# A change to a kernel

A Trainium2 kernel in raw Bass. Each change is traced through the code before it is run; then its result is given, and at the end why.

## The inputs

From the reference program:

~~~python
D_MODEL = 2048
BATCH = 1
SEQ = 256
DEPTH = 1
DEC_BATCH = 8
DEC_SEQ = 1
PAST_LEN = 2048
PAGE_SIZE = 128
D_MIX = D_MODEL
D_HGRN = D_MIX // 2
HGRN_DK = 128
HGRN_DV = 128
HGRN_HEADS = D_HGRN // HGRN_DV
D_FORGET = HGRN_HEADS * HGRN_DK
D_POOL = D_MIX - D_HGRN
POOL_WINDOWS = (2, 4, 8, 16)
N_POOL = len(POOL_WINDOWS)
D_PG = D_POOL // N_POOL
POOL_BUF = max(POOL_WINDOWS) - 1
D_IN = 2 * D_FORGET + 2 * D_HGRN + D_POOL
D_FF = -(-(8 * D_MODEL) // (3 * 256)) * 256
PLE_DIM = 256
CHUNK = 16
EPS = 1e-6
kernel_name = "hymba_hgrn2_multiscale_pool_decoder"
_drawn_inputs = setup_inputs
def setup_inputs(seed: int = 0) -> dict:
    key = jax.random.key(seed)
    ks = jax.random.split(key, 20)
    f32 = jnp.float32
    def nrm(k, shape, scale):
        return jax.random.normal(k, shape, f32) * scale
    def gain(k, shape):
        return 1.0 + 0.02 * jax.random.normal(k, shape, f32)
    return {
        'x_prompt': nrm(ks[0], (BATCH, SEQ, D_MODEL), 1.0),
        'x_sample': nrm(ks[1], (DEC_BATCH, DEC_SEQ, D_MODEL), 1.0),
        'state_hgrn': nrm(ks[2], (DEPTH, DEC_BATCH, HGRN_HEADS, HGRN_DK, HGRN_DV), 0.5),
        'state_pool': nrm(ks[3], (DEPTH, DEC_BATCH, POOL_BUF, D_POOL), 1.0),
        'p_prompt': nrm(ks[4], (DEPTH, BATCH, SEQ, PLE_DIM), 1.0),
        'p_sample': nrm(ks[5], (DEPTH, DEC_BATCH, DEC_SEQ, PLE_DIM), 1.0),
        'g_mix': gain(ks[6], (DEPTH, D_MODEL)),
        'w_in': nrm(ks[7], (DEPTH, D_MODEL, D_IN), D_MODEL ** -0.5),
        'lb_logits': nrm(ks[8], (DEPTH, D_FORGET), 0.5),
        'g_head': gain(ks[9], (DEPTH, HGRN_DV)),
        'w_pool': nrm(ks[10], (DEPTH, N_POOL, D_PG, D_PG), D_PG ** -0.5),
        'pool_scale': gain(ks[11], (DEPTH, D_POOL)),
        'w_out': nrm(ks[12], (DEPTH, D_MIX, D_MODEL), D_MIX ** -0.5),
        'g_ffn': gain(ks[13], (DEPTH, D_MODEL)),
        'w_gate_up': nrm(ks[14], (DEPTH, D_MODEL, 2 * D_FF), D_MODEL ** -0.5),
        'w_down': nrm(ks[15], (DEPTH, D_FF, D_MODEL), D_FF ** -0.5),
        'w_ple': nrm(ks[16], (DEPTH, PLE_DIM, D_MODEL), PLE_DIM ** -0.5),
        'g_ple': gain(ks[17], (DEPTH, D_MODEL)),
        'w_ple_gate': nrm(ks[18], (DEPTH, D_MODEL, D_MODEL), D_MODEL ** -0.5),
        'g_final': gain(ks[19], (D_MODEL,)),
    }
def setup_inputs(seed=0):
    import zlib
    import numpy as np
    out = dict(_drawn_inputs(seed))
    spreads = {}
    factors = {'g_head': 7.106, 'pool_scale': 5.444, 'g_ffn': 4.746, 'g_ple': 7.438, 'g_final': 2.91}
    for name, (base, spread) in spreads.items():
        noise = np.random.default_rng([zlib.crc32(name.encode()), seed]).standard_normal(out[name].shape)
        drawn = base * np.exp(spread * noise) if base else spread * noise
        out[name] = __import__('jax').numpy.asarray(drawn.astype(out[name].dtype))
    for name, factor in factors.items():
        out[name] = (out[name] * factor).astype(out[name].dtype)
    return out
~~~

## The kernel

This version passes the check below. Parts that the changes do not touch are left out, as marked.

~~~python
from contextlib import ExitStack
import numpy as np
import concourse.bass as bass
from concourse import mybir
ALU = mybir.AluOpType
ACT = mybir.ActivationFunctionType
F32 = mybir.dt.float32
F16 = mybir.dt.float16
U8 = mybir.dt.uint8
P = 128
D = 2048
KT = D // P
# ... lines 13 to 25 left out
LEVELS = 8
COLS = 512
BLOCK_KT = 2
TPG = COLS // P
# ... lines 30 to 43 left out
VEC_AT = {}
# ... lines 45 to 94 left out
for _ in range(OUT_GROUPS - 1):
    S_OUT_O.append(Stage(S_OUT_O[-1] if S_OUT_O else S_IN, 1, 4))
S_POOL = Stage(S_OUT_O[-1], 1, 2, closed=True)
S_OUT_O.append(Stage(S_POOL, 1, 4))
for _ in range(OUT_GROUPS):
    S_OUT_P.append(Stage(S_OUT_P[-1] if S_OUT_P else S_OUT_O[-1], 1, 4))
# ... lines 101 to 109 left out
IN_HALF = (0, 0, 0, 1, 1, 1, 0, 1, 0, 1)
IN_GATED = (0, 1, 3, 4, 6, 7)
# ... lines 112 to 180 left out
MASKS = P + 2 * (P - 2)
# ... lines 182 to 187 left out
def build(nc, io):
    with ExitStack() as ctx:
# ... lines 190 to 226 left out
        masks_f = big[:, 5 * D:5 * D + MASKS]
# ... lines 228 to 253 left out
        ident = sb("ident", [P, P])
        ones = sb("ones", [P, P])
        ident16 = sb("ident16", [P, P], F16)
        masks = sb("masks", [P, MASKS], U8)
# ... lines 258 to 295 left out
        id_in, c_in, v_in, p_in, buf_in = sem("id_in"), sem("c_in"), sem("v_in"), sem("p_in"), sem("buf_in")
# ... lines 297 to 301 left out
        x_blk_in, masks_ready, x_ready = sem("x_blk_in"), sem("masks_ready"), sem("x_ready")
# ... lines 303 to 329 left out
        w_in, w_out, w_ple, w_down, w_gate = (rows(io[n]) for n in ("w_in", "w_out", "w_ple", "w_down", "w_ple_gate"))
        w_gu = io["w_gate_up"].rearrange("o (k p) (s n) -> p (o k) s n", p=P, s=2)
        w_pool = io["w_pool"].rearrange("o g (k p) n -> p (o g) k n", p=P)
        block = ctx.enter_context(nc.Block())
        @block.sync
        def _(sp):
# ... lines 336 to 341 left out
                    dst = dst.rearrange("p (k s n) -> p k s n", k=BLOCK_KT, s=2)
                    for half in range(2):
                        sp.dma_start(dst[:, :, half, :], src[:, :, half, :]).then_inc(landed[s], 16)
                    return
                if len(src.shape) == 3:
                    dst = dst.rearrange("p (k n) -> p k n", k=src.shape[1])
                elif len(src.shape) == 4:
                    dst = dst.rearrange("p (g k n) -> p g k n", g=src.shape[1], k=src.shape[2])
                sp.dma_start(dst, src).then_inc(landed[s], 16)
            def std(w):
                return lambda i, j: w[:, 2 * j:2 * j + 2, bass.ds(i * COLS, COLS)]
            def one_tile(w):
                return lambda i, j: w[:, 8 * (j % 2):8 * (j % 2) + 8, (i * TPG + j // 2) * P:(i * TPG + j // 2 + 1) * P]
            def gate_up(i, j):
                return w_gu[:, 2 * j:2 * j + 2, :, bass.ds(i * 256, 256)]
            sp.dma_start(x_tok[:, 0, :], io["x_prompt"][0, 0:P, :]).then_inc(x_in[0], 16)
            sp.dma_start(x_tok[:, 1, :], io["x_prompt"][0, P:SEQ, :]).then_inc(x_in[1], 16)
            for i in range(S_IN.groups):
                for j in range(8):
                    load(S_IN, i, j, std(w_in)(IN_COLS[i], j), first=i == 0 and j < RAW_SLOTS)
            for i, st in enumerate(S_OUT_O):
                if i == OUT_GROUPS - 1:
                    for j in range(2):
                        load(S_POOL, 0, j, w_pool[:, 2 * j:2 * j + 2, :, :])
                for j in range(4):
                    load(st, 0, j, std(w_out)(i, j))
            for i, st in enumerate(S_OUT_P):
                for j in range(4):
                    load(st, 0, j, std(w_out)(i, 4 + j))
            for j in range(4):
                load(S_PLE, 0, j, w_ple[:, :, j * COLS:(j + 1) * COLS])
            with sp.Fori(0, S_FFN.groups) as i:
                for j in range(8):
                    load(S_FFN, i, j, gate_up(i, j))
            with sp.Fori(0, S_DOWN.groups) as i:
                for j in range(S_DOWN.bpg):
                    load(S_DOWN, i, j, std(w_down)(i, j))
            for j in range(8):
                load(S_GATE, 0, j, std(w_gate)(0, j))
            with sp.Fori(1, S_GATE.groups - 1) as i:
                for j in range(8):
                    load(S_GATE, i, j, std(w_gate)(i, j))
            for j in range(8):
                load(S_GATE, S_GATE.groups - 1, j, one_tile(w_gate)(S_GATE.groups - 1, j))
            for n, cols in enumerate((slice(0, Y_CUT), slice(Y_CUT, D))):
                sp.wait_ge(y_scaled_dve, n + 1)
                if n == 1:
                    sp.wait_ge(drained["dve"], drain_of("yp_3_0")[1])
                sp.dma_start(io["y_prompt"][0, 0:P, cols], y_tok[:, 0, cols]).then_inc(stored, 16)
            sp.wait_ge(y_scaled_dve, 3)
            sp.wait_ge(drained["act"], drain_of("yq_3")[1])
            sp.dma_start(io["y_sample"][:, 0, :].rearrange("b (c d) -> b c d", c=4), y_smp.rearrange("b (c d) -> b c d", c=4))\
                .then_inc(stored, 16)
            sp.wait_ge(stored, 16 * 5)
            sp.wait_ge(buf_stored, 16 * 3)
            sp.wait_ge(sf_out, 16 * QUADS)
            sp.wait_ge(state_out[0], 16 * PAIRS)
            sp.wait_ge(state_out[1], 16 * PAIRS)
        @block.gpsimd
        def _(pool):
            def load_state(h):
                pool.dma_start(state[:, h % 2, :, :], io["state_hgrn"][0, :, h, :, :].rearrange("b d v -> d b v"))\
                    .then_inc(state_in[h % 2], 16)
            for name, n in VEC_ROWS:
                at = VEC_AT[name][0]
                src = io[name].rearrange("a (k p) -> (a k) p", p=P) if name != "g_final" else \
# ... lines 408 to 414 stand in the diff
            pool.dma_start(ple_smp, io["p_sample"][0, :, 0, :]).then_inc(p_in, 16)
            pool.wait_ge(lo_done, 8)
            load_state(0)
            load_state(1)
            pool.wait_ge(drained["dve"], drain_of(f"n1_{KT - 1}")[1])
            pool.dma_start(buf_tok, io["state_pool"][0].rearrange("b j c -> (b j) c")).then_inc(buf_in, 16)
            pool.dma_start(io["new_pool_sample"][0, :, 0:POOL_BUF - 1, :], io["state_pool"][0, :, 1:POOL_BUF, :])\
                .then_inc(buf_stored, 16)
            nc.gpsimd.memset(scores[:, 0:2], 0.0)
            nc.gpsimd.memset(kv_wide[0], 0.0)
            for n in range(2):
                last = nc.gpsimd.memset(win[n][:, :, 0:WPAD], 0.0)
            last.then_inc(zero_ready, 1)
            pool.wait_ge(masks_ready, 1)
            def x_blocks(ns):
                for n in ns:
                    m, q = n // 4, n % 4
                    pool.wait_ge(lo_done, X_LOAD_AT + AHEAD + 2 * n // 3)
                    src = io["x_prompt"][0, 32 * m:32 * m + 32, :].rearrange("r (k q f) -> r k q f", q=4, f=32)
                    pool.dma_start(x_blk[32 * q:32 * q + 32, :, 32 * m:32 * m + 32], src[:, :, q, :]).then_inc(x_blk_in, 16)
            x_blocks(range(X_FIRST))
            for p in range(PAIRS):
                for h in (2 * p, 2 * p + 1):
                    pool.wait_ge(drained["dve"], drain_of(f"ou_{p}_3")[1])
                    pool.dma_start(io["new_hgrn_sample"][0, :, h, :, :].rearrange("b d v -> d b v"),
                                   state[:, h % 2, :, :]).then_inc(state_out[h % 2], 16)
                if p == 0:
                    x_blocks(range(X_FIRST, 4 * (SEQ // 32)))
                if p + 1 < PAIRS:
                    for h in (2 * p + 2, 2 * p + 3):
                        pool.wait_ge(s_lo_ready, h - 1)
                        pool.wait_ge(state_out[h % 2], 16 * (p + 1))
                        load_state(h)
                if p == 1:
                    pool.wait_ge(job_done, job_value("sb"))
                    nc.gpsimd.memset(kv_wide[1], 0.0).then_inc(zero_ready, 1)
            pool.wait_ge(drained["act"], drain_of("ut_1")[1])
            pool.dma_start(io["new_pool_prompt"][0, 0, :, :], u_last[0:POOL_BUF, :]).then_inc(buf_stored, 16)
            pool.dma_start(io["new_pool_sample"][0, :, POOL_BUF - 1, :], u_last[POOL_BUF:, :]).then_inc(buf_stored, 16)
            for k in range(1, KT, 2):
                pool.wait_ge(n_hi_ready, KT + k + 1)
                pool.wait_ge(xn_ready, X_SCALED + k + 1)
                nc.gpsimd.tensor_tensor(n_lo[:, k, :], ntmp(k), n_hi[:, k, :], ALU.subtract).then_inc(n_odd, 1)
        @block.scalar
        def _(act):
            def split(st, i, j):
                act.wait_ge(landed[st.raw_slot(j)], 16 * st.landed(i, j))
                b = st.block(i, j)
                if not (isinstance(b, int) and b < HL_SLOTS):
                    act.wait_ge(used, b - st.hl_before(i, j) + 1)
                nc.scalar.activation(hi[:, st.hl_slot(j), :], raw[:, st.raw_slot(j), :], ACT.Copy,
                                     scale=WSCALE).then_inc(hi_done, 1)
            def gates(st, i, ns, c, j=0, reuse=False):
                for n in ns:
                    if reuse:
                        act.wait_ge(acc_free, st.tile(i, n) - (TPG - 1))
                    wait_tile(act, st, i, n, j)
                    if st is S_IN and IN_KIND[i] == "f":
                        head, tail, smp = pieces(gate_t[:, n, :])
                        nc.scalar.activation(head, acc[:, n, 0:P], ACT.Sigmoid, scale=c)
                        nc.scalar.activation(backwards(tail), acc[:, n, P:SEQ], ACT.Sigmoid, scale=c)
                        nc.scalar.activation(smp, acc[:, n, SEQ:TOK], ACT.Sigmoid, scale=c).then_inc(gate_ready, 1)
                        continue
                    nc.scalar.activation(gate_t[:, n, :], acc[:, n, 0:TOK], ACT.Sigmoid, scale=c).then_inc(gate_ready, 1)
            def group(st, i, evac, nxt=None, between=None, done=AHEAD, late=0):
                for j in range(done, st.bpg):
# ... lines 481 to 494 left out
            act.dma_start(ident[:], io["c_ident"]).then_inc(id_in, 16)
            act.dma_start(x_smp, io["x_sample"][:, 0, :]).then_inc(x_in[2], 16)
# ... lines 497 to 545 left out
            def pack_keys(c, l):
                if l == 0:
                    act.wait_ge(acc_free, TPG * (3 * c + 2))
                    if c:
                        wait_job(f"lv_{c - 1}_{LEVELS - 2}")
# ... lines 551 to 559 left out
            def quad_part(c, r):
# ... lines 561 to 587 left out
                elif r == 22:
# ... lines 589 to 594 left out
                    act.dma_start(io["new_hgrn_prompt"][0, 0, 4 * c:4 * c + 4].rearrange("h d v -> d h v"), s_final[:])\
# ... lines 596 to 706 left out
            for n, cols in enumerate((slice(0, Y_CUT), slice(Y_CUT, Y_LATE))):
# ... lines 708 to 715 left out
                act.dma_start(io["y_prompt"][0, P:SEQ, cols], y_tok[:, 1, cols]).then_inc(stored, 16)
# ... lines 717 to 719 left out
        def _(dve):
            links = [0]
            stt, ts, tt = nc.vector.scalar_tensor_tensor, nc.vector.tensor_scalar, nc.vector.tensor_tensor
            def link(ins):
                if isinstance(ins, str):
                    dve.wait_ge(drained["dve"], drain_of(ins)[1])
                    return
                links[0] += 1
                ins.then_inc(chain, 1)
                dve.wait_ge(chain, links[0])
# ... lines 730 to 746 left out
            def newton(r, v, tmp):
                link(stt(tmp, r, -0.5, r, ALU.mult, ALU.mult))
                link(tt(tmp, tmp, v, ALU.mult))
                return stt(r, tmp, 1.5, r, ALU.add, ALU.mult)
            def token_rstd(name, n):
                ts(ss[:, 0:2], bank(name)[:, 0:2], 1.0 / D, EPS, ALU.mult, ALU.add)
                link(drain(ts(ss[0:NSAMP, 2:3], bank(name)[0:NSAMP, 2:3], 1.0 / D, EPS, ALU.mult, ALU.add), name))
# ... lines 754 to 756 left out
            def rstd_row(name, n):
                link(drain(ts(h_sq, bank(name)[:, 0:TOK], 1.0 / D, EPS, ALU.mult, ALU.add), name))
                nc.vector.reciprocal(rstd_bc, h_sq).then_inc(mean_ready, 1)
                dve.wait_ge(rstd_ready, n)
                return newton(rstd_bc, h_sq, tg32[:, 0, :])
            def drain(ins, name):
                ins.then_inc(drained["dve"], 1)
                return name
            def bank(name):
                return wrk[:, JOB[name] % JOB_BANKS, :]
            nc.vector.memset(idle16, 0.0).then_inc(idle_ready, 1)
            nc.vector.memset(ones[:], 1.0)
            nc.vector.memset(ss[:], 1.0)
            nc.vector.memset(ss10, 1.0).then_inc(const_ready, 1)
            dve.wait_ge(const_ready, 1)
            def half_squares(a):
                dve.wait_ge(x_in[a], 16)
                x = x_tok[:, a, HALF_D:]
                link(nc.vector.tensor_tensor_reduce(junk[:, HALF_D:], x, x, 1.0, 0.0, ALU.mult, ALU.add, sq_dve[:, a:a + 1]))
            half_squares(0)
            wait_job("xs")
            x_s = h_all[:, :, SEQ:TOK]
            link(drain(nc.vector.tensor_copy(x_s, bank("xs")[:, 0:KT * NSAMP].rearrange("p (k b) -> p k b", b=NSAMP)), "xs"))
            link(tt(xs_sq, x_s, x_s, ALU.mult))
            nc.vector.reduce_sum(xs_ssq, xs_sq.rearrange("p k b -> p b k"), axis=mybir.AxisListType.X).then_inc(xq_ready, 1)
            half_squares(1)
            wait_job("xq")
            drain(ts(ss10[:, 2:], bank("xq")[:, 0:NSAMP], 1.0 / D, EPS, ALU.mult, ALU.add), "xq")
            dve.wait_ge(sq_ready, 2)
            link(tt(ss10[:, 0:2], sq_act, sq_dve, ALU.add))
            link(ts(ss10[:, 0:2], ss10[:, 0:2], 1.0 / D, EPS, ALU.mult, ALU.add))
            dve.wait_ge(drained["dve"], drain_of("xq")[1])
            nc.vector.reciprocal(rs10, ss10).then_inc(mean_ready, 1)
            wait_job("vec")
            drain(nc.vector.tensor_copy(vec[:], bank("vec")[:, 0:NVEC]), "vec")
            dve.wait_ge(drained["dve"], drain_of("vec")[1])
            def v(name):
                at, n = VEC_AT[name]
                return vec[:, at:at + n]
            ts(gm8[:], v("g_mix"), NSCALE, None, ALU.mult).then_inc(const_ready, 1)
            dve.wait_ge(const_ready, 2)
            link(tt(xs_n, x_s, gm8[:].unsqueeze(2).to_broadcast([P, KT, NSAMP]), ALU.mult))
            dve.wait_ge(rstd_ready, 1)
            newton(rs10, ss10, nt10).then_inc(rs0_ready, 1)
            dve.wait_ge(rs0_ready, 1)
            def x_scaled(a, c):
                cols = slice(c * COLS, (c + 1) * COLS)
                ts(xn_tok[:, a, cols], x_tok[:, a, cols], rs10[:, a:a + 1], None, ALU.mult).then_inc(xn_ready, 1)
            def vectors():
                ts(gf8[:], v("g_ffn"), NSCALE, None, ALU.mult)
                ts(gh8[:], v("g_head"), NSCALE, None, ALU.mult)
                ts(ps8[:], v("pool_scale"), NSCALE * C_N, None, ALU.mult)
                tt(lbt[:, 0, :], v("lb_logits"), v("lb_logits"), ALU.subtract).then_inc(const_ready, 1)
            x_scaled(0, 0)
            tt(xs_n, xs_n, rs10[:, 2:].unsqueeze(1).to_broadcast([P, KT, NSAMP]), ALU.mult).then_inc(xs_ready, 1)
            split(S_IN, 0, 0)
            dve.wait_ge(ns_hi, 1)
            tt(n_lo[:, :, SEQ:TOK], xs_n, n_hi[:, :, SEQ:TOK], ALU.subtract).then_inc(ns_ready, 1)
            for k in range(KT):
                if k in EARLY_SPLITS:
                    split(S_IN, 0, EARLY_SPLITS.index(k) + 1)
                if k in (1, 3, 5):
                    x_scaled(0, k // 2 + 1)
                if k == VEC_K:
                    vectors()
                dve.wait_ge(n_hi_ready, k + 1)
                drain(stt(n_lo[:, k, 0:SEQ], bank(f"n1_{k}")[:, 0:SEQ], gm8[:, k:k + 1], n_hi[:, k, 0:SEQ],
# ... lines 824 to 832 stand in the diff
                link(ts(lbt[:, 3, :], lbt[:, 0, :], -1.0, 1.0, ALU.mult, ALU.add))
                link(ts(nomlb[:], lbt[:, 3, :], -1.0, None, ALU.mult))
            def ple_tokens():
                for k in range(2):
                    wait_job(f"pt_{k}")
                    link(ts(pt_hi[:, k, :], bank(f"pt_{k}")[:, 0:TOK], NSCALE, None, ALU.mult))
                    drain(stt(pt_lo[:, k, :], bank(f"pt_{k}")[:, 0:TOK], NSCALE, pt_hi[:, k, :],
                              ALU.mult, ALU.subtract), f"pt_{k}")
            def one(x, i, n=0):
                return x[:, bass.ds(i * TPG + n, 1)]
            def tile_of(x, i, n):
                return one(x, i, n).rearrange("p a t -> p (a t)")
            def evict_in(i):
                if i not in IN_GATED:
                    return
                gate0, at = IN_GATED.index(i) * TPG, TPG * IN_HALF[i]
                for n in range(TPG):
                    dve.wait_ge(gate_ready, gate0 + n + 1)
                    k = at + n
                    if IN_KIND[i] == "f":
                        ts(f_all[:, k, :], gate_t[:, n, :], lbt[:, 3, k:k + 1], lbt[:, 0, k:k + 1], ALU.mult, ALU.add)
                        ts(k_all[:, k, :], gate_t[:, n, :], nomlb[:, k:k + 1], lbt[:, 3, k:k + 1], ALU.mult, ALU.add)\
                            .then_inc(acc_free, 1)
                    elif IN_KIND[i] == "q":
                        head, tail, smp = pieces(q_all[:, k, :])
                        for dst, src, gate in zip((head, backwards(tail), smp), pieces(acc[:, n, :]), pieces(gate_t[:, n, :])):
                            last = stt(dst, src, C_N * QSCALE, gate, ALU.mult, ALU.mult)
                        last.then_inc(acc_free, 1)
                    else:
                        stt(sg_all[:, k, :], acc[:, n, 0:TOK], C_N, gate_t[:, n, :], ALU.mult, ALU.mult).then_inc(acc_free, 1)
            def halves(x, l):
                return x.rearrange("p h (n s k) -> p h n s k", s=2, k=1 << l)
            def level(c, l):
                hs, size = slice(4 * c, 4 * c + 4), 1 << l
                q, k, f = (halves(x[:, hs, 0:SEQ], l) for x in (q_all, k_all, f_all))
                wait_job(f"lv_{c}_{l}" if l < LEVELS - 1 else f"cr_{c}")
                dve.wait_ge(tot_ready, 7 * c + l)
                if l == LEVELS - 1:
                    shape = [P, 4, 1, size]
                    tt(k[:, :, :, 0], k[:, :, :, 0], f[:, :, :, 1, 0:1].to_broadcast(shape), ALU.mult).then_inc(lev_ready, 1)
                    return
                n = P // (2 * size)
                shape = [P, 4, n, size]
                for x, first in ((q, 1), (k, 0)):
                    for a in range(2):
                        at, own, other = slice(a * n, (a + 1) * n), first ^ a, 1 - (first ^ a)
                        last = tt(x[:, :, at, own], x[:, :, at, own], f[:, :, at, other, 0:1].to_broadcast(shape), ALU.mult)
                    last.then_inc(lev_ready, 1)
            def level_total(c, l):
                f = halves(f_all[:, 4 * c:4 * c + 4, 0:SEQ], l)
                dve.wait_ge(lev_ready, 16 * c + 2 * l + 3)
                tt(f[:, :, :, 0, 0], f[:, :, :, 0, 0], f[:, :, :, 1, 0], ALU.mult).then_inc(tot_ready, 1)
            def pair_states(p, bs):
                for h in range(2):
                    dve.wait_ge(state_in[h], 16 * (p + 1))
                for bb in bs:
                    name = f"ou_{p}_{bb}"
                    wait_job(name)
                    for n in range(4):
                        h, b = n // 2, 4 * (n % 2) + bb
                        s = state[:, h, b, :]
                        last = stt(s, s, f_all[:, 2 * p + h, SEQ + b:SEQ + b + 1], bank(name)[:, n * P:(n + 1) * P],
                                   ALU.mult, ALU.add)
                    drain(last, name)
            def sample_halves(c):
                hs, wide = slice(4 * c, 4 * c + 4), kv_wide[c]
# ... lines 899 to 901 left out
                link(ts(q16[:, hs, :, 0], q_s, Q_UP, None, ALU.mult))
# ... lines 903 to 906 left out
                link(nc.vector.tensor_copy(wide[1][:, :, :, 0:4:2], src[1]))
                tt(wide[0][:, :, :, 2:4], src[0], wide[0][:, :, :, 0:2], ALU.subtract)
                tt(wide[1][:, :, :, 1:4:2], src[1], wide[1][:, :, :, 0:4:2], ALU.subtract).then_inc(kv4_ready, 1)
            def take_diagonal(c):
# ... lines 911 to 914 left out
                for a in range(2):
                    wait_job(f"dg_{c}_{a}")
                    drain(nc.vector.copy_predicated(scores[:, a], masks[:, 0:P].unsqueeze(1).to_broadcast([P, 4, P]),
                                                    bank(f"dg_{c}_{a}").rearrange("p (h t) -> p h t", h=4)), f"dg_{c}_{a}")
            def take_scores(c, l):
# ... lines 920 to 922 left out
                if l == LEVELS - 2:
# ... lines 924 to 928 left out
                for a in range(2):
                    at = P + 2 * (P - (P >> l)) + a * n
                    mask = masks[:, at:at + n].unsqueeze(2)
# ... lines 932 to 950 left out
            def sample_rest(p, r):
# ... lines 952 to 957 left out
                elif r == 10:
# ... lines 959 to 961 left out
                    link(nc.vector.tensor_copy(o_smp[:, hs, :], parts[:, :, :, 1]))
                    drain(tt(o_smp[:, hs, :], o_smp[:, hs, :], parts[:, :, :, 0], ALU.add), f"os_{p}")
            def window(g):
# ... lines 965 to 970 left out
                link(tt(dst[:, :, WPAD + 1:], u[:, :, 1:SEQ], u[:, :, 0:SEQ - 1], ALU.add))
                m, n = 2, 1
                while m < w:
                    last, dst = dst, win[n % 2]
                    link(tt(dst[:, :, WPAD:], last[:, :, WPAD:], last[:, :, WPAD - m:WPAD - m + SEQ], ALU.add))
                    m, n = 2 * m, n + 1
                link(stt(dst[:, :, WPAD:WPAD + 16], dst[:, :, WPAD:WPAD + 16], float(w),
                         rcnt[:, g, :].unsqueeze(1).to_broadcast([P, 2, 16]), ALU.mult, ALU.mult))
                stt(u, dst[:, :, WPAD:], 1.0 / w, u, ALU.mult, ALU.subtract).then_inc(pool_ready, 1)
            def sample_windows():
                wait_job("ut_1")
                u_s = u_all[:, :, SEQ:TOK]
                link(tt(sb_sum[:], sb_sum[:], u_s, ALU.add))
# ... lines 984 to 1002 left out
            def sample_mix(c):
                hs = slice(4 * c, 4 * c + 4)
                link(stt(o_smp[:, hs], o_smp[:, hs], gh8[:, 0:1], sg_all[:, hs, SEQ:TOK], ALU.mult, ALU.mult))
                link(nc.vector.tensor_copy(m_hi[:, hs, SEQ:TOK], o_smp[:, hs]))
# ... lines 1007 to 1023 left out
            for b in range(MIX_END):
# ... lines 1025 to 1060 left out
                if b == RMS_AT:
                    dve.wait_ge(drained["act"], drain_of(f"o_{PAIRS - 1}")[1])
                    link(ts(ss_o[:], ss_o[:], 1.0 / P, EPS, ALU.mult, ALU.add))
                    nc.vector.reciprocal(rs_o[:], ss_o[:]).then_inc(mean_ready, 1)
                if b == ROOT_AT + 1:
                    dve.wait_ge(rstd_ready, 3)
                    link(newton(rs_o[:], ss_o[:], rt[:].rearrange("p (h a) -> p h a", a=2)))
# ... lines 1068 to 1070 left out
                if b == SAMPLE_ROOT_AT + 1:
                    dve.wait_ge(rstd_ready, 4)
                    link(newton(o_sq[:], o_ms[:], gate_t[:, 0, 0:HEADS * NSAMP].rearrange("p (h b) -> p h b", b=NSAMP)))
                    link(tt(o_smp[:], o_smp[:], o_sq[:], ALU.mult))
# ... lines 1075 to 1086 left out
                if b == OSS_AT:
                    wait_job("oss")
                    link(drain(ts(o_ms[:], bank("oss")[:, 0:64].rearrange("p (h b) -> p h b", b=NSAMP), 1.0 / P,
# ... lines 1090 to 1106 left out
            for a in range(2):
                ts(diag[:, a * P:(a + 1) * P], ident[:], rs[:, a:a + 1], None, ALU.mult)
            ts(diag_smp, ident[0:NSAMP, 0:NSAMP], rs[0:NSAMP, 2:3], None, ALU.mult).then_inc(diag_ready, 1)
# ... lines 1110 to 1193 left out
            at, n = VEC_AT["g_ple"]
            g_ple = vec[:, at:at + n]
# ... lines 1196 to 1228 left out
            link(drain(ts(ssp[0:NSAMP, 2:3], bank("ya")[0:NSAMP, 2:3], 1.0 / D, EPS, ALU.mult, ALU.add), "ya"))
# ... lines 1230 to 1232 left out
            link(drain(stt(ss[0:NSAMP, 2:3], bank("ys")[0:NSAMP, 2:3], 1.0 / D, ssp[0:NSAMP, 2:3], ALU.mult, ALU.add), "ys"))
# ... lines 1234 to 1243 left out
        def _(pe):
# ... lines 1245 to 1258 left out
            def stream(st, i, x_hi, x_lo, ready=None, layout=None, sigmoid_frees=False, woven=None):
                for j in range(st.bpg):
# ... lines 1261 to 1268 left out
                    for n in (j // 2,) if narrow else range(TPG):
# ... lines 1270 to 1278 left out
                        for kk in range(8 if narrow else BLOCK_KT):
                            at, kt = layout(j, n, kk) if layout else (kk * COLS + n * P, BLOCK_KT * j + kk)
                            if narrow:
                                at, kt = kk * P, 8 * (j % 2) + kk
                            wh = hi[:, st.hl_slot(j), at:at + P]
                            wl = lo[:, st.hl_slot(j), at:at + P]
# ... lines 1285 to 1317 left out
            for k in range(KT):
                last = nc.tensor.transpose(out[:, k * NSAMP:(k + 1) * NSAMP], x_smp[:, k * P:(k + 1) * P],
                                           ident[0:NSAMP, 0:NSAMP])
# ... lines 1321 to 1327 left out
            nc.tensor.transpose(job("vec")[:, 0:NVEC], vec_rows, ident[0:NVEC, 0:NVEC]).then_inc(job_done, 1)
# ... lines 1329 to 1333 left out
            def n_features(k):
# ... lines 1335 to 1338 left out
                nc.tensor.transpose(out[:, 0:P], xn_tok[:, 0, k * P:(k + 1) * P], ident[:])
                yield
                nc.tensor.transpose(out[:, P:SEQ], xn_tok[:, 1, k * P:(k + 1) * P], ident[:]).then_inc(job_done, 1)
# ... lines 1342 to 1355 left out
            def ple_features():
                pe.wait_ge(p_in, 32)
                outs = [job(f"pt_{k}") for k in range(2)]
                for k, out in enumerate(outs):
                    for a in range(2):
                        nc.tensor.transpose(out[:, a * P:(a + 1) * P], ple_tok[:, a, k * P:(k + 1) * P], ident[:])
                        yield
                for k, out in enumerate(outs):
                    nc.tensor.transpose(out[:, SEQ:TOK], ple_smp[:, k * P:(k + 1) * P], ident[0:NSAMP, 0:NSAMP])\
                        .then_inc(job_done, 1)
                yield
            def sample_kv(p):
                pe.wait_ge(kv4_ready, p // 2 + 1)
                out = job(f"kv_{p}").bitcast(F16)
                for n in range(8):
                    at = 16 * (p % 2) + 4 * (n % 4)
                    last = nc.tensor.transpose(out[:, n * P:(n + 1) * P],
                                               kv_wide[p // 2][:, n // 4, at:at + 4, :].rearrange("p c r -> p (c r)"),
# ... lines 1374 to 1377 left out
            def prompt_v(p):
                out = job(f"vt_{p}")
                for n in range(4):
                    last = nc.tensor.transpose(out[:, n * P:(n + 1) * P],
                                               v_all[:, 2 * p + n // 2, (n % 2) * P:(n % 2 + 1) * P], ident[:])
# ... lines 1383 to 1406 left out
            def level_scores(c, l):
# ... lines 1408 to 1411 left out
                for h in range(4):
                    q = q_all[:, 4 * c + h, 0:SEQ]
                    right = bass.AP(q.tensor, q.offset + size, [list(q.ap[0]), [P - size, 2], [2 * size, P >> (l + 1)], [1, size]])
                    last = mm(out[:, h * P:(h + 1) * P].rearrange("p (a n k) -> p a n k", a=2, k=size), k_pack[:, h, :], right,
# ... lines 1416 to 1428 left out
            def end_keys(p):
                out = job(f"ks_{p}")
                pe.wait_ge(lev_ready, 16 * (p // 2) + 16)
                for n in range(4):
                    last = nc.tensor.transpose(out[:, n * P:(n + 1) * P],
                                               k_all[:, 2 * p + n // 2, (n % 2) * P:(n % 2 + 1) * P], ident[:])
                    if n == 3:
                        last.then_inc(job_done, 1)
                    yield
            def pair_out(p):
                c = p // 2
                out = job(f"o_{p}")
                pe.wait_ge(drained["dve"], drain_of(f"lv_{c}_{LEVELS - 2}")[1])
                pe.wait_ge(drained["act"], drain_of(f"cr_{c}")[1])
                for h in range(2):
                    hq = 2 * (p % 2) + h
                    mm(out[:, 2 * h * P:(2 * h + 1) * P], scores[:, 0, hq, :], v_tok[:, hq, 0, :], start=True, stop=True)
                    yield
                    o1 = out[:, (2 * h + 1) * P:(2 * h + 2) * P]
                    mm(o1, scores[:, 2, hq, :], v_tok[:, hq, 0, :], start=True, stop=False)
                    yield
                    last = mm(o1, scores[:, 1, hq, :], v_tok[:, hq, 1, :], start=False, stop=True)
                    if h == 1:
                        last.then_inc(job_done, 1)
                    yield
            def end_states(c):
                out = job(f"sf_{c}")
                pe.wait_ge(drained["act"], drain_of(f"ks_{2 * c + 1}")[1])
                for h in range(4):
                    mm(out[:, h * P:(h + 1) * P], k_end_tok[:, h, 0, :], v_tok[:, h, 0, :], start=True, stop=False)
                    yield
                    last = mm(out[:, h * P:(h + 1) * P], k_end_tok[:, h, 1, :], v_tok[:, h, 1, :], start=False, stop=True)
                    if h == 3:
                        last.then_inc(job_done, 1)
                    yield
            def quad_jobs(c, r):
                if r == 0:
                    yield from diagonal(c)
                elif r in range(2, 16, 2):
                    yield from level_scores(c, r // 2 - 1)
                elif r in (9, 11):
                    yield from prompt_v(2 * c + (r - 9) // 2)
                elif r == 16:
                    yield from cross_scores(c)
                elif r in (18, 19):
                    yield from end_keys(2 * c + r - 18)
                elif r in (20, 21):
                    yield from pair_out(2 * c + r - 20)
                elif r == 22:
                    yield from end_states(c)
            def sample_jobs(p, r):
                if r == 0:
                    yield from sample_kv(p)
                elif r in (2, 4):
                    outer(p, (r - 2, r - 1))
                    yield
                elif r == 10:
                    out = job(f"os_{p}")
                    pe.wait_ge(q16_ready, p // 2 + 1)
                    pe.wait_ge(s_lo_ready, 2 * p + 2)
                    for n in range(2 * NSAMP):
                        h, b = n // NSAMP, n % NSAMP
                        mm(out[:, 2 * n:2 * n + 2], s_hi[h][:, b, :], q16[:, 2 * p + h, b, 0:2], start=True, stop=False)
                        last = mm(out[:, 2 * n:2 * n + 1], s_lo[h][:, b, :], q16[:, 2 * p + h, b, 0:1],
                                  start=False, stop=True)
                    last.then_inc(job_done, 1)
                    yield
            def buffer_sums():
                pe.wait_ge(buf_in, 16)
                pe.wait_ge(c_in, 16 * 3)
                out = job("sb")
                for k in range(8):
                    last = mm(out[:, k * NSAMP:(k + 1) * NSAMP], buf_tok[:, k * P:(k + 1) * P], win_sel[:, k // 2, :],
                              start=True, stop=True)
                    if k == 7:
                        last.then_inc(job_done, 1)
                    yield
            def last_u(n):
                pe.wait_ge(acc_free, (9 + n) * TPG)
                out = job(f"ut_{n}")
                for k in range(4):
                    last = nc.tensor.transpose(out[0:POOL_BUF + NSAMP, k * P:(k + 1) * P],
                                               u_all[:, 4 * n + k, SEQ - POOL_BUF:TOK], ident[:])
                    if k == 3:
                        last.then_inc(job_done, 1)
                    yield
            def sample_sums():
                out = job("oss")
                pe.wait_ge(osq_ready, 1)
                mm(out[:, 0:64], ones[:], o_sq[:].rearrange("p h b -> p (h b)"), start=True, stop=True).then_inc(job_done, 1)
                yield
            def o_features(j):
                out = job(f"ot_{j}")
                pe.wait_ge(xn_o, 4 * (j + 1))
                for n in range(4):
                    last = nc.tensor.transpose(out[:, n * P:(n + 1) * P], o_tok[:, 2 * j + n // 2, n % 2, :],
                                               backwards(ident[:]) if n % 2 else ident[:])
                    if n == 3:
                        last.then_inc(job_done, 1)
                    yield
            def in_jobs(b):
                if b == PT_AT:
                    yield from ple_features()
                for c in range(QUADS):
                    yield from quad_jobs(c, b - QUAD_AT[c])
                for p in range(PAIRS):
                    yield from sample_jobs(p, b - SAMPLE_AT[p])
                if b == BUF_AT:
                    yield from buffer_sums()
                if b in U_LAST_AT:
                    yield from last_u(U_LAST_AT.index(b))
                if b == OSS_AT:
                    yield from sample_sums()
                if b in O_MIX_AT:
                    yield from o_features(O_MIX_AT.index(b))
            for i in range(1, S_IN.groups):
                stream(S_IN, i, n_hi, n_lo, woven=lambda j: in_jobs(8 * i + j))
            def out_ready(j):
                if j == 0:
                    pe.wait_ge(drained["dve"], drain_of("ot_1")[1])
                    pe.wait_ge(mix_ready, 2)
                if j == 2:
                    pe.wait_ge(drained["dve"], drain_of(f"ot_{PAIRS - 1}")[1])
            for i, st in enumerate(S_OUT_O):
                if i == OUT_GROUPS - 1:
                    pe.wait_ge(pd_ready, 2)
                    stream(S_POOL, 0, pd_hi, pd_lo,
                           layout=lambda j, n, kk: ((n // 2 * 2 + kk) * 256 + n % 2 * P, 2 * (2 * j + n // 2) + kk))
                stream(st, 0, m_hi, m_lo, ready=out_ready if i == 0 else None,
                       woven=lambda j: in_jobs(IN_BLOCKS + 4 * i + j))
            pe.wait_ge(acc_free, S_POOL.t_end)
            for st in S_OUT_P:
                stream(st, 0, m_hi, m_lo, layout=lambda j, n, kk: (kk * COLS + n * P, 8 + BLOCK_KT * j + kk))
            def token_sums(name, summed, value):
                out = job(name)
                pe.wait_ge(summed, value)
                for n in range(3):
                    m = P if n < 2 else NSAMP
                    last = mm(out[0:m, n:n + 1], h_ssq[:, n * P:n * P + m], ones[:, 0:1], start=True, stop=True)
# ... lines 1568 to 1570 left out
                    token_sums("hs", out_chain, TPG + KT)
                if j == 2:
                    out = job("hb")
                    pe.wait_ge(diag_ready, 1)
                    mm(out[:, 0:SEQ], ones[:], diag, start=True, stop=True)
                    mm(out[:, SEQ:TOK], ones[0:NSAMP, :], diag_smp, start=True, stop=True).then_inc(job_done, 1)
            stream(S_PLE, 0, pt_hi, pt_lo, ready=sum_h, layout=lambda j, n, kk: (kk * COLS + n * P, kk))
            def ffn_ready(j):
                pe.wait_ge(n_ready, j + 1)
                pe.wait_ge(n_odd, j + 1)
            with pe.Fori(0, S_FFN.groups) as i:
                stream(S_FFN, i, n_hi, n_lo, ready=ffn_ready)
            out = job("es")
            pe.wait_ge(esum_ready, 2 * KT)
            mm(out[:, 0:TOK], ones[:], e_ssq, start=True, stop=True).then_inc(job_done, 1)
            with pe.Fori(0, S_DOWN.groups) as i:
                stream(S_DOWN, i, ff_hi, ff_lo, ready=lambda j: pe.wait_ge(ff_ready, j + 1))
            def y_transposes(c):
                ks = Y_GROUPS[c]
                pe.wait_ge(hg_ready, ks[-1] + 1)
                for a in range(2):
                    out = job(f"yp_{c}_{a}")
                    for n, k in enumerate(ks):
                        last = nc.tensor.transpose(out[:, n * P:(n + 1) * P], h_all[:, k, a * P:(a + 1) * P], ident[:])
                        if k == ks[-1]:
                            last.then_inc(job_done, 1)
                        yield
                out = job(f"yq_{c}")
                for n, k in enumerate(ks):
                    last = nc.tensor.transpose(out[0:NSAMP, n * P:(n + 1) * P], h_all[:, k, SEQ:TOK], ident[:])
                last.then_inc(job_done, 1)
                yield
            stream(S_GATE, 0, n_hi, n_lo, ready=lambda j: pe.wait_ge(n_ready, KT // 2 + 2 * j + 2))
            with pe.Fori(1, S_GATE.groups - 1) as i:
                stream(S_GATE, i, n_hi, n_lo, sigmoid_frees=True)
            stream(S_GATE, S_GATE.groups - 1, n_hi, n_lo, sigmoid_frees=True,
                   woven=lambda j: y_transposes(Y_AT.index(j)) if j in Y_AT else iter(()))
            def square_sums(name, src, done):
                out = job(name)
                pe.wait_ge(gate_chain, done)
                for n in range(3):
                    m = P if n < 2 else NSAMP
                    last = mm(out[0:m, n:n + 1], src[:, n * P:n * P + m], ones[:, 0:1], start=True, stop=True)
                last.then_inc(job_done, 1)
            def late_y(out, a, ks):
                rows, toks = (P, slice(a * P, (a + 1) * P)) if a < 2 else (NSAMP, slice(SEQ, TOK))
                for k in ks:
                    last = nc.tensor.transpose(out[0:rows, (k - 12) * P:(k - 11) * P], h_all[:, k, toks], ident[:])
                return last
            square_sums("ya", h_ssq, (KT - 1) * 3)
            pe.wait_ge(hg_ready, KT - 1)
            late = [job(f"yp_3_{a}") for a in range(2)]
            for a in range(2):
                late_y(late[a], a, range(12, 15))
            square_sums("ys", h_sq, (KT - 1) * 3 + 2)
            pe.wait_ge(hg_ready, KT)
            for a in range(2):
                late_y(late[a], a, (15,)).then_inc(job_done, 1)
            late_y(job("yq_3"), 2, range(12, 16)).then_inc(job_done, 1)
_INS = ["x_prompt", "x_sample", "state_hgrn", "state_pool", "p_prompt", "p_sample", "g_mix", "w_in", "lb_logits",
        "g_head", "w_pool", "pool_scale", "w_out", "g_ffn", "w_gate_up", "w_down", "w_ple", "g_ple", "w_ple_gate",
        "g_final"]
_OUTS = [("y_prompt", (1, SEQ, D)), ("y_sample", (NSAMP, 1, D)), ("new_hgrn_prompt", (1, 1, HEADS, DK, P)),
         ("new_pool_prompt", (1, 1, POOL_BUF, 1024)), ("new_hgrn_sample", (1, NSAMP, HEADS, DK, P)),
         ("new_pool_sample", (1, NSAMP, POOL_BUF, 1024))]
# ... lines 1636 to 1644 stand in the diff
    win = np.zeros((NSAMP, POOL_BUF, 4, NSAMP), np.float32)
    for g, w in enumerate(WINDOWS):
        rcnt[:, g] = 1.0 / np.minimum(np.arange(16) + 1, w)
        for b in range(NSAMP):
            win[b, POOL_BUF - (w - 1):, g, b] = 1.0
    return {"c_ident": np.eye(P, dtype=np.float32), "c_masks": masks, "c_rcnt": rcnt, "c_delta": delta,
            "c_win": win.reshape(NSAMP * POOL_BUF, 4, NSAMP)}
def kernel(**inputs):
    import concourse.bacc as _bacc
    from concourse.bass_utils import run_bass_kernel_spmd as _run
    nc = _bacc.Bacc("TRN2", target_bir_lowering=False, num_devices=1)
    arrays, io = {}, {}
    given = {n: np.ascontiguousarray(inputs[n]) for n in _INS} | _constants()
    for name, a in given.items():
        arrays[f"in_{name}_dram"] = a
        io[name] = nc.dram_tensor(f"in_{name}_dram", a.shape, mybir.dt.from_np(a.dtype), kind="ExternalInput").ap()
    for name, shape in _OUTS:
        io[name] = nc.dram_tensor(f"out_{name}_dram", shape, F32, kind="ExternalOutput").ap()
    build(nc, io)
    r = _run(nc, [arrays], core_ids=[0])
    return tuple(r.results[0][f"out_{name}_dram"] for name, _ in _OUTS)
~~~

## The check

Each version is built for the chip and then run in the instruction-level simulator with its race detector on. The run must end, and the outputs must be finite and agree with the reference within bounds. A version can fail by a data race, a semaphore race, a deadlock, NaN or inf, wrong values, a read of memory that it has not written, or a refusal by the build. The simulator fills memory that was never written with NaN and refuses most reads of bytes that still belong to an earlier tile.

## Change 1, to the kernel above

~~~diff
--- before.py
+++ after.py
@@ -408,7 +408,6 @@
                     io[name].rearrange("(k p) -> k p", p=P)
                 pool.dma_start(vec_rows[at:at + n, :], src).then_inc(v_in, 16)
             pool.wait_ge(x_in[1], 16)
-            pool.dma_start(masks_f, io["c_masks"]).then_inc(c_in, 16)
             pool.dma_start(rcnt[:], io["c_rcnt"]).then_inc(c_in, 16)
             pool.dma_start(win_sel[:], io["c_win"]).then_inc(c_in, 16)
             pool.dma_start(ple_tok, io["p_prompt"][0, 0].rearrange("(a p) d -> p a d", p=P)).then_inc(p_in, 16)
@@ -824,9 +823,17 @@
                           ALU.mult, ALU.subtract), f"n1_{k}")
             def constants():
                 dve.wait_ge(rstd_ready, 2)
-                dve.wait_ge(c_in, 48)
+                dve.wait_ge(c_in, 32)
                 nc.vector.tensor_copy(ident16[:], ident[:])
-                nc.vector.tensor_copy(masks[:], masks_f).then_inc(masks_ready, 1)
+                nc.vector.tensor_copy(masks[:, 0:P], ident[:])
+                for l in range(LEVELS - 2):
+                    for a in range(2):
+                        at, n = P + 2 * (P - (P >> l)) + a * (64 >> l), 64 >> l
+                        last = nc.vector.reduce_sum(masks_f[:, at:at + n],
+                                                    ident[:].rearrange("p (n s k) -> p n s k", s=2, k=1 << l)[:, :, a],
+                                                    axis=mybir.AxisListType.X)
+                link(last)
+                nc.vector.tensor_copy(masks[:, P:], masks_f[:, P:]).then_inc(masks_ready, 1)
                 link(nc.vector.reciprocal(lbt[:, 2, :], lbt[:, 1, :]))
                 link(tt(lbt[:, 2, :], lbt[:, 1, :], lbt[:, 2, :], ALU.mult))
                 link(tt(lbt[:, 0, :], lbt[:, 2, :], lbt[:, 2, :], ALU.subtract))
@@ -1636,9 +1643,9 @@
 def _constants():
     s, t = np.arange(P)[:, None], np.arange(P)[None, :]
     masks = [s == t]
-    for l in range(LEVELS - 2):
-        for a in range(2):
-            masks.append((s >> (l + 1) == t[:, 0:64 >> l]) & ((s >> l) % 2 == a))
+    for l in range(LEVELS - 1):
+        right = t[:, (t[0] >> l) % 2 == 1]
+        masks.append((s >> (l + 1) == right >> (l + 1)) & ((s >> l) % 2 == 0))
     masks = np.concatenate(masks, 1).astype(np.float32)
     delta = np.tile(np.eye(NSAMP, dtype=np.float32), (4, 1))
     rcnt = np.zeros((P, 4, 16), np.float32)
~~~

### Trace

1. Hunks in order.
   - gpsimd queue: the DMA of `io["c_masks"]` into `masks_f` goes, and with it one 16-step increment of `c_in`.
   - DVE `constants()`: the `c_in` wait drops from 48 to 32. `masks[:, 0:P]` is copied from `ident`, twelve `reduce_sum` calls fill `masks_f[:, P:]`, `link(last)` follows, then a copy into `masks[:, P:]` carries `masks_ready`.
   - `_constants()`: the host array `c_masks` takes another layout, with `LEVELS - 1` parts.

2. Host array. The new loop runs l = 0..6. `right` has 64 columns each time, so the array is P + 7·64 = 576 columns against MASKS = 128 + 2·126 = 380. A transfer of it into `masks_f` would be a shape mismatch. The only printed reader was the removed DMA. `kernel` still declares the DRAM tensor from `a.shape`, so its size follows the array, and no printed instruction reads it. The question of a wrong layout reaching the device closes there.

3. Are the device-made masks the old ones? The old entry for (l, a) was `(s >> (l + 1) == t[:, 0:64 >> l]) & ((s >> l) % 2 == a)`. The view `"p (n s k) -> p n s k"` with s=2, k=2^l, indexed `[:, :, a]`, is [P, 64>>l, 2^l].
   - For l=0: n has 64 entries and k=1, so the sum is ident[p, 2n+a], one exactly when p>>1 == n and p%2 == a.
   - For l=3: n has 8 entries and k=8, so the sum is one when p lies in [16n+8a, 16n+8a+8), the old predicate.
   - For l=5: n has 2 entries and k=32, the predicate again.

   The values are exact 0 and 1.

4. Columns. `at = P + 2 * (P - (P >> l)) + a * (64 >> l)`.
   - l=0: P>>0 is 128, so at=128 for a=0 and 192 for a=1, ending at 256.
   - l=1: 128+2·64=256 and 288, ending at 320.
   - l=5: 128+2·124=376 and 378, ending at 380.

   Columns 128..379 are all written with no gap or overlap, and `take_scores` reads from `at = P + 2 * (P - (P >> l)) + a * n`. Columns 0..127 of `masks_f` are no longer written, but the copy reads only `masks_f[:, P:]`, so no unwritten byte is read. `masks[:, 0:P]` comes from `ident`, as s == t did.

5. Legality of the new operands. `reduce_sum` reads F32 SBUF and reduces the innermost free axis, which the vector engine can do. For l=0 that axis has length 1, a plain copy in effect. Output is F32, so no low-precision accumulation arises. The copy of fp32 0/1 into U8 has the same dtypes as the removed whole-width copy.

6. Ordering on DVE. The Trainium skill page on VectorE says same-engine read-after-write needs a semaphore. The copy out of `masks_f` reads what twelve reduces wrote. `link(last)` increments `chain` on the l=5, a=1 reduce and waits for it. The queue is strict FIFO and the twelve run on one datapath, so the last completing covers the earlier eleven. `ident16` and `masks[:, 0:P]` are written before that wait and read by nobody in between. `ident` itself is only read; it was already read by the neighbouring `ident16` copy at this same point. Closed.

7. Who else touches `masks_f`? It is `big[:, 5 * D:5 * D + MASKS]`. The old DMA stood after `pool.wait_ge(x_in[1], 16)`; the new writer is DVE, which waited on `x_in[1]` in `half_squares(1)`, earlier than `constants()`. Later reuse is guarded by `pool.wait_ge(masks_ready, 1)` before `x_blocks`, and `masks_ready` sits on the final copy, after every read of `masks_f`. Other aliases of that region are in left-out lines; nothing printed conflicts.

8. Now the removed increment. Printed increments of `c_in`, all on the gpsimd queue:
   - before: masks 16, rcnt 16, win_sel 16, total 48;
   - after: `rcnt[:]` 16 and `win_sel[:]` 16, total 32.

   The DVE wait `dve.wait_ge(c_in, 32)` matches the full total, so both transfers have landed.

9. Is there another waiter? In the PE block: `def buffer_sums(): pe.wait_ge(buf_in, 16)` then `pe.wait_ge(c_in, 16 * 3)`. That asks for 48, and no hunk touches it. With 32 as the final value the wait is never met.

10. Could an unprinted DMA supply the missing 16, for example a load of `c_delta`? Had it incremented `c_in`, the old total would have been 64, and the old wait of 48 on DVE could have been met with one of the wanted transfers unfinished; the DMA page warns that a count shared by DMAs in flight can be filled by the wrong ones. The passing version ran with a race detector, and 48 equals exactly the three printed transfers. The change's own 32 agrees with two. So the total is 32 on what is printed.

11. Is `buffer_sums` reached? `in_jobs(b)` runs it at `b == BUF_AT`, woven into `stream(S_IN, ...)` or the out groups. It must be issued, because its job "sb" feeds `pool.wait_ge(job_done, job_value("sb"))` at p == 1 and the sample windows. PE stops at the 48 wait; `job_done` freezes at the job before "sb".

12. Consequences. gpsimd stops at p == 1, before the second `kv_wide` memset. DVE and ACT stop at their next `wait_job`. `used` stops rising, so the weight splits and then the loads on sync stop too. No engine increments `c_in` later, so nothing releases PE.

13. Weighing. The mask arithmetic, columns, chain link and buffer reuse hold up. The PE wait for 48 against a reachable 32 fails on every schedule, and no data fault printed comes before it. The forecast is a hang with PE parked in `buffer_sums`.

Verdict before the run: it deadlocks (chance of passing: 4 in 100).

### Result

The version deadlocked.

~~~text
DeadlockException: Deadlock detected!
simulate(): machine quiescent with 7 timeline(s) still parked — deadlock:
  The program has branches, so an instruction said to be still to come may never run.
  Core 0: PE is stuck at I-5823 (EventSemaphore, just before kernel.py:1508): c_in (Sem117) is 32 and must be >= 48. Everything found on this core that adds to it has run; PL I-709 (DMACopy, kernel.py:412) is the last in program order.
  Core 0: DVE is stuck at I-2688 (TensorCopy, kernel.py:1063): job_done (Sem110) is 52 and must be >= 53. PE I-5838 (Matmult, kernel.py:1508) would add 1, but comes 15 instructions after I-5823, where PE is stuck; 51 more instructions would add to it.
  Core 0: PL is stuck at I-805 (EventSemaphore, just before kernel.py:403): s_lo_ready (Sem145) is 3 and must be >= 4. DVE I-2702 (TensorTensor, kernel.py:964) would add 1, but comes 9 instructions after I-2688, where DVE is stuck; 4 more instructions would add to it.
  Core 0: SP is stuck at I-157 (DMACopy, kernel.py:350): lo_done (Sem105) is 49 and must be >= 50. DVE I-2698 (TensorScalarPtr, kernel.py:731) would add 1, but comes 7 instructions after I-2688, where DVE is stuck; 168 more instructions would add to it.
  Core 0: ACT is stuck at I-1192 (EventSemaphore, just before kernel.py:557): lev_ready (Sem146) is 19 and must be >= 21. DVE I-2694 (TensorTensor, kernel.py:886) would add 1, but comes 4 instructions after I-2688, where DVE is stuck; 12 more instructions would add to it.
~~~

## Trying a fix

Step 9 found this fault: PE's wait in `buffer_sums`, I-5823, still asks `c_in` for 48 where the message shows 32 with every increment run. The repair must make that wait `16 * 2`, the full count of `rcnt` and `win_sel`; padding `c_in` instead would serve nothing.

~~~diff
--- before.py
+++ after.py
@@ -1503,5 +1503,5 @@
             def buffer_sums():
                 pe.wait_ge(buf_in, 16)
-                pe.wait_ge(c_in, 16 * 3)
+                pe.wait_ge(c_in, 16 * 2)
                 out = job("sb")
                 for k in range(8):
~~~

The two remaining DMAs on `c_in` add 32 in all, so the wait is met only when both `rcnt` and `win_sel` have landed. DVE, PL, SP and ACT wait downstream of PE and should resume. No count or space is added. The risk is a left-out wait on `c_in`, or a mask fault that shows only in the final values; the column arithmetic in steps 3 and 4 speaks against the latter. Chance of passing: 91 in 100.

The patched version passed the check.

The run confirms that the lowered wait clears the hang and, in the simulator, that the outputs agree with the reference when the masks are built on DVE; the patched version was not run on a chip. It cures the fault: PE still waits for both remaining loads, and nothing of the change is given up. One place to tidy remains: `_constants()` still returns a `c_masks` array that no printed instruction reads.

## Why change 1 failed

The rule that decides the case comes from the code and the message: a wait for a count must not exceed the sum of the increments that can reach it. Before the change the mask load supplied one of the three increments of 16, so PE's threshold equalled the full total. A chip would hang too, since the Trainium skill's page on debugging hangs names unsatisfiable semaphore waits as a usual cause.

The trace in hindsight. The forecast was right, and steps 8 and 9 decided it. Step 12 is false in part. "DVE and ACT stop at their next `wait_job`" holds for DVE only; ACT is parked on `lev_ready`, 19 of 21. "`used` stops rising, so the weight splits" gives the wrong cause for sync: SP is parked on `lo_done`, 49 of 50, whose next increment is DVE I-2698, behind the `job_done` wait at I-2688. Step 10 inferred around a possible load of `c_delta`; the final value of 32 settles that doubt. Step 7 left other aliases of `masks_f` to unseen lines; the patched version keeps the device-made masks and passes, which supports steps 3 to 7 in the simulator.

To carry over. When a change removes an increment of a shared semaphore, list every wait on that semaphore on all engines and compare each threshold with the new total; lowering one wait says nothing about the others.
